# A change to a kernel

A Trainium2 kernel in raw Bass. Each change is traced through the code before it is run; then its result is given, and at the end why.

## The inputs

From the reference program:

~~~python
D_MODEL = 1024
BATCH = 1
SEQ = 256
DEPTH = 4
DEC_BATCH = 8
DEC_SEQ = 1
PAST_LEN = 256
PAGE_SIZE = 128
N_MIXERS = 3
N_RET_LAYERS = (DEPTH + 2) // 3
N_POOL_LAYERS = (DEPTH + 1) // 3
N_ATT_LAYERS = DEPTH // 3
RET_HEADS = 4
RET_DK = D_MODEL // RET_HEADS
RET_DV = 2 * D_MODEL // RET_HEADS
RET_CHUNK = 128
RET_IN = 2 * RET_HEADS * RET_DK + 2 * RET_HEADS * RET_DV
POOL_WINDOWS = (2, 4, 8, 16)
POOL_GROUPS = len(POOL_WINDOWS)
POOL_GW = D_MODEL // POOL_GROUPS
POOL_PREV = max(POOL_WINDOWS) - 1
ATT_GROUPS = ((128, 1), (512, 4), (2048, 16))
ATT_HEADS = 16
ATT_DH = D_MODEL // ATT_HEADS
ATT_IN = len(ATT_GROUPS) * 3 * ATT_HEADS * ATT_DH
FFN_HIDDEN = ((8 * D_MODEL + 3 * 256 - 1) // (3 * 256)) * 256
NORM_EPS = 1e-6
GN_EPS = 1e-5
NEG_INF = -1e30
kernel_name = 'hybrid_retention_pool_dilated_decoder_step'
_drawn_inputs = setup_inputs
def setup_inputs(seed: int = 0) -> dict:
    key = jax.random.key(seed)
    ks = jax.random.split(key, 16)
    d = D_MODEL
    def nrm(k, shape, scale=1.0):
        return jax.random.normal(k, shape, jnp.float32) * scale
    wb = [min(w, PAST_LEN) for (w, _) in ATT_GROUPS]
    return {
        'x_prompt': nrm(ks[0], (BATCH, SEQ, d)),
        'x_sample': nrm(ks[1], (DEC_BATCH, DEC_SEQ, d)),
        'state_ret': nrm(ks[2], (N_RET_LAYERS, DEC_BATCH, RET_HEADS, RET_DK, RET_DV)),
        'state_pool': nrm(ks[3], (N_POOL_LAYERS, DEC_BATCH, POOL_PREV, d)),
        'cache_kv_g0': nrm(ks[4], (N_ATT_LAYERS, DEC_BATCH, wb[0], 2, ATT_HEADS, ATT_DH)),
        'cache_kv_g1': nrm(ks[5], (N_ATT_LAYERS, DEC_BATCH, wb[1], 2, ATT_HEADS, ATT_DH)),
        'cache_kv_g2': nrm(ks[6], (N_ATT_LAYERS, DEC_BATCH, wb[2], 2, ATT_HEADS, ATT_DH)),
        'norm_gains': 1.0 + nrm(ks[7], (DEPTH, 4, d), 0.05),
        'w_in_ret': nrm(ks[8], (N_RET_LAYERS, d, RET_IN), d ** -0.5),
        'w_out_ret': nrm(ks[9], (N_RET_LAYERS, RET_HEADS * RET_DV, d), (RET_HEADS * RET_DV) ** -0.5),
        'w_grp_pool': nrm(ks[10], (N_POOL_LAYERS, POOL_GROUPS, POOL_GW, POOL_GW), POOL_GW ** -0.5),
        'scale_pool': 1.0 + nrm(ks[11], (N_POOL_LAYERS, d), 0.1),
        'w_in_attn': nrm(ks[12], (N_ATT_LAYERS, d, ATT_IN), d ** -0.5),
        'w_out_attn': nrm(ks[13], (N_ATT_LAYERS, d, d), d ** -0.5),
        'w_ffn_in': nrm(ks[14], (DEPTH, d, 2 * FFN_HIDDEN), d ** -0.5),
        'w_ffn_out': nrm(ks[15], (DEPTH, FFN_HIDDEN, d), FFN_HIDDEN ** -0.5),
    }
def setup_inputs(seed=0):
    import zlib
    import numpy as np
    out = dict(_drawn_inputs(seed))
    spreads = {}
    factors = {}
    for name, (base, spread) in spreads.items():
        noise = np.random.default_rng([zlib.crc32(name.encode()), seed]).standard_normal(out[name].shape)
        drawn = base * np.exp(spread * noise) if base else spread * noise
        out[name] = __import__('jax').numpy.asarray(drawn.astype(out[name].dtype))
    for name, factor in factors.items():
        out[name] = (out[name] * factor).astype(out[name].dtype)
    return out
~~~

## The kernel

This version passes the check below. Parts that the changes do not touch are left out, as marked.

~~~python
from contextlib import ExitStack
import numpy as np
import concourse.bass as bass
from concourse import mybir
F32 = mybir.dt.float32
F32R = mybir.dt.float32r
ALU = mybir.AluOpType
ACT = mybir.ActivationFunctionType
AX = mybir.AxisListType
P = 128
D = 1024
SEQ = 256
DECB = 8
T = SEQ + DECB
KD = D // P
# ... lines 16 to 18 left out
RH, RDK, RDV = 4, 256, 512
AH, ADH = 16, 64
# ... lines 21 to 25 left out
UC = 256
# ... lines 27 to 35 left out
def shape_tables():
# ... lines 37 to 57 left out
    at = 0
# ... lines 59 to 71 left out
    att[:, at + AH:at + 2 * AH] = b_new
    at += 2 * AH
    for b in range(DECB):
        for j, g in enumerate((1, 1, 1, 1, 2, 2, 0, 1)):
            att[[DECB * g + b, 32 + DECB * g + b], at + 8 * b + j] = 1.0
# ... lines 77 to 82 stand in the diff
     w_grp, scale_pool, w_in_attn, w_out_attn, w_ffn_in, w_ffn_out, t_base, t_ret, t_pool, t_att,
     y_prompt, y_sample, ret_p, ret_s, pool_p, pool_s, kv0_p, kv0_s, kv1_p, kv1_s, kv2_p, kv2_s) = io
    caches, kv_p, kv_s = (cache0, cache1, cache2), (kv0_p, kv1_p, kv2_p), (kv0_s, kv1_s, kv2_s)
    def rows(w):
        return w.rearrange("(k p) n -> p k n", p=P)
    units = []
    where = {}
    for sub in range(N_SUB):
        lay = sub // 2
        where[sub, "in"] = len(units)
        if sub % 2:
            wi, wo = rows(w_ffn_in[lay]), rows(w_ffn_out[lay])
# ... lines 95 to 101 left out
        elif lay % 3 == 0:
            wi, wo = rows(w_in_ret[lay // 3]), rows(w_out_ret[lay // 3])
            for h in range(RH):
                for c in (h * RDK, D + h * RDK, 2 * D + h * RDV, 2 * D + h * RDV + UC,
                          4 * D + h * RDV, 4 * D + h * RDV + UC):
                    units.append(wi[:, :, c:c + UC])
            where[sub, "out"] = len(units)
            for p, a in ((0, 0), (1, 0), (0, 8), (1, 8), (2, 0), (2, 8), (3, 0), (3, 8)):
                units.append(wo[:, a:a + 8, p * UC:(p + 1) * UC])
        elif lay % 3 == 1:
            where[sub, "out"] = len(units)
            for g in range(4):
                units.append(rows(w_grp[0, g]))
# ... lines 115 to 124 stand in the diff
    NU = len(units)
    size = [int(np.prod(u.shape[1:])) for u in units]
    on_pool = []
# ... lines 128 to 130 left out
        after = sub % 2 == 1 and sub // 2 % 3 == 0
# ... lines 132 to 155 left out
    def gn_cols(h, late=False):
# ... lines 157 to 164 left out
    with ctx:
        def sb(name, shape, dt=F32, stack=ctx):
            return stack.enter_context(nc.sbuf_tensor(name, shape, dt))
        def sem(name):
            return ctx.enter_context(nc.semaphore(name))
        acc = ctx.enter_context(nc.psum_tensor("acc", [P, 4, 512], F32))
        mix = ctx.enter_context(nc.psum_tensor("mix", [P, 4, 512], F32))
# ... lines 172 to 177 left out
        g_hi_all = sb("g_hi", [P, KD, T + DECB], F32R)
        g_lo_all = sb("g_lo", [P, KD, T + DECB], F32R)
        g_hi, g_lo = g_hi_all[:, :, 0:T], g_lo_all[:, :, 0:T]
# ... lines 181 to 258 left out
        sc = (sc0, sc1)
        TB = (tatt[:, 0:3 * P], tatt[:, 3 * P:6 * P])
# ... lines 261 to 268 stand in the diff
            return r
        SCORE = [blocks_at(n).get("score") for n in range(46)]
        TURN = [blocks_at(n).get("turn") for n in range(46)]
        VALUE = [blocks_at(n).get("value") for n in range(46)]
        def rows_scored(j):
            return 2 * (j // 3) + (j % 3 > 0)
        def rows_whole(j):
# ... lines 276 to 286 stand in the diff
        hi_split, lo_by_dve, lo_by_pool = sem("hi_split"), sem("lo_by_dve"), sem("lo_by_pool")
        unit_done, half_done, acc_read = sem("unit_done"), sem("half_done"), sem("acc_read")
# ... lines 289 to 319 left out
        row_turned, row_evac, kv_stored = sem("row_turned"), sem("row_evac"), sem("kv_stored")
# ... lines 321 to 323 left out
        sc_done, sc_biased, max_ready, p_exp, rl_ready, p_ready = (
            sem("sc_done"), sem("sc_biased"), sem("max_ready"), sem("p_exp"), sem("rl_ready"), sem("p_ready"))
        pt_done, pt_ready, pv_done, pv_read = sem("pt_done"), sem("pt_ready"), sem("pv_done"), sem("pv_read")
# ... lines 327 to 335 left out
        block = ctx.enter_context(nc.Block())
        @block.sync
        def _(sp):
            def cache_piece(quad, kv, g):
                buf, landed = ((kc, kc_in), (vc, vc_in))[kv]
                cols = slice(quad * UC, (quad + 1) * UC)
                if g == 0:
                    src = cache0[0].rearrange("b w t h e -> w b t (h e)")[:, :, kv, cols]
                    sp.dma_start(buf[:, :, 0, :], src).then_inc(landed, 16)
                elif g == 1:
                    src = cache1[0].rearrange("b (w s) t h e -> w b s t (h e)", s=4)[:, :, 0, kv, cols]
                    sp.dma_start(buf[0:64, :, 1, :], src).then_inc(landed, 16)
                else:
# ... lines 349 to 356 stand in the diff
                    src = avrow[:, quad % 2, g]
                    if g == 0:
# ... lines 359 to 361 left out
                    sp.dma_start(out, src).then_inc(row_stored[quad % 2], 16)
                sout = kv_s[g][0, :, 0].rearrange("b t h e -> b t (h e)")[:, kind - 1, cols]
                sp.dma_start(sout, srow[:, g, kind - 1, :]).then_inc(srow_stored[quad % 2], 16)
            sp.dma_start(x_rows[:, :, 0:D // 2], x_half[:, :, 0:D // 2]).then_inc(in_x, 16)
            for u in range(NU):
                n = u - where[ATT_SUB, "in"]
                if n == 3:
                    sp.wait_ge(cache_zeroed, 2)
# ... lines 370 to 389 stand in the diff
                    sp.wait_ge(lo_by_pool if on_pool[v] else lo_by_dve, lo_count[v])
                k = units[u].shape[1]
                sp.dma_start(raw[:, u % RAW, 0:k * UC].rearrange("p (k n) -> p k n", k=k), units[u])\
                    .then_inc(raw_landed[u % RAW], 16)
            for half in range(2):
                cols = slice(512 * half, 512 * half + 512)
                sp.wait_ge(fin_by_act, 2 * half + 2)
                sp.dma_start(y_sample.rearrange("b s d -> (b s) d")[:, cols], srows_out[:, cols]).then_inc(stored, 16)
                sp.wait_ge(fin_by_dve, half + 1)
                sp.dma_start(y_prompt[0].rearrange("(c p) d -> p c d", p=P)[:, :, cols], rows_out[:, :, cols])\
                    .then_inc(stored, 16)
            sp.wait_ge(stored, 64)
        @block.scalar
        def _(act):
# ... lines 404 to 411 left out
            def pre_norm(sub):
                kind = 0 if sub % 2 == 0 else 2
# ... lines 414 to 426 left out
                A(std[:], mix[:, 0, 0:T], ACT.Sqrt, bias=eps_rms, scale=1.0 / D).then_inc(std_ready, 1)
            def post_gain(sub, p):
                kind = 1 if sub % 2 == 0 else 3
# ... lines 430 to 433 left out
            def post_square(sub, p):
                pair = pair_at[sub, "out"] + p
                if p < 3:
                    act.wait_ge(acc_read, pair + 1)
# ... lines 438 to 440 left out
                else:
                    for t in range(2):
# ... lines 443 to 446 left out
                        A(sq[:, 6 + t, :], acc[:, 2 * (pair % 2) + t, 0:T], ACT.Square).then_inc(y_squared, 1)
            def root_table():
                A(warm[:], eps_rms, ACT.Sqrt)
            def post_std(sub):
                act.wait_ge(stat, 2 * sub + 2)
                A(std[:], mix[:, 0, 0:T], ACT.Sqrt, bias=eps_rms, scale=1.0 / D).then_inc(std_ready, 1)
                act.wait_ge(acc_read, pair_at[sub, "out"] + 4)
# ... lines 454 to 458 left out
            act.dma_start(x_rows[:, :, D // 2:D], x_half[:, :, D // 2:D]).then_inc(in_rest, 16)
            def first_norm():
                for k in range(KD):
                    act.wait_ge(init_read, k + 1)
                    A(g_hi[:, k, :], xT[:, k, :], ACT.Copy, scale=gains[:, k, 0:1]).then_inc(g_hi_ready, 1)
# ... lines 464 to 470 left out
                A(std[:], mix[:, 0, 0:T], ACT.Sqrt, bias=eps_rms, scale=1.0 / D).then_inc(std_ready, 1)
            def ret_mixer(sub):
                r = ret_subs.index(sub)
                u0 = where[sub, "in"]
                if r:
                    act.wait_ge(unit_done, u0)
# ... lines 477 to 506 left out
                def gn_square(h, late=False):
                    cols = gn_cols(h, late)
                    act.wait_ge(gn_cent, 5 * r + h + late + 1)
# ... lines 510 to 523 left out
                for h in range(RH):
                    gh, par = RH * r + h, h % 2
# ... lines 526 to 620 left out
            def ffn(sub):
                lay = sub // 2
                u0, uo = where[sub, "in"], where[sub, "out"]
                p0 = pair_at[sub, "in"]
                for j in range(KF // 2):
# ... lines 626 to 648 left out
                    act.wait_ge(acc_read, p0 + 2 * j + 1)
# ... lines 650 to 675 left out
            def att_mixer(sub):
                u0, p0, uo = where[sub, "in"], pair_at[sub, "in"], where[sub, "out"]
                act.wait_ge(cache_zeroed, 1)
# ... lines 679 to 685 stand in the diff
                    if kv == 0 and krows[0]:
                        act.wait_ge(kv_stored, 16 * krows[0])
                    if quad >= 2 and n % 6 == 0:
                        act.wait_ge(row_stored[par], 16 * 3 * (quad // 2))
                    if quad and n % 6 == 0:
                        act.wait_ge(srow_stored[1 - par], 16 * 6 * ((quad + 1) // 2))
                        act.wait_ge(new_k_in, 16 * 3 * quad)
                        act.wait_ge(new_v_in, 16 * 3 * quad)
                    A(dst, mix[:, 2, :].rearrange("p (c k) -> p c k", c=2), ACT.Copy)
                    A(srow[:, g, kv, :], mix[0:DECB, 3, 0:UC], ACT.Copy).then_inc(row_evac, 1)
                    if kv == 0:
                        act.wait_ge(row_evac, n + 1)
                    if kv:
                        return
                    cols = slice(quad * UC, (quad + 1) * UC)
                    out = kv_p[g][0, 0].rearrange("w t h e -> w t (h e)")[:, 0, cols]
                    if g == 0:
                        src = dst[:, 1, :]
                    else:
                        out, src = out.rearrange("(c p) n -> p c n", p=P), dst
                    act.dma_start(out, src).then_inc(kv_stored, 16)
                    krows[0] += 1
                def exps(j):
                    e = rows_scored(j)
                    act.wait_ge(max_ready, e + 1)
                    for x in range(2):
                        at = 2 * (e % 2) + x
# ... lines 713 to 715 left out
                def scaled(j):
                    e = rows_scored(j)
                    act.wait_ge(rl_ready, e + 1)
                    for x in range(2):
                        at = 2 * (e % 2) + x
                        rows = sc[e % 2][:, x].rearrange("p b n -> p (b n)")
                        ins = A(rows, rows, ACT.Copy, scale=rl[:, at:at + 1])
                    ins.then_inc(p_ready, 1)
                def turned_out(j):
                    act.wait_ge(pt_done, j + 1)
                    A(block_of(j), mix[:, 0:2, 0:3 * P], ACT.Copy).then_inc(pt_ready, 1)
                def decode(quad, s):
                    if s == 0:
                        act.wait_ge(qr_turned, quad + 1)
                        A(qs[0:3 * DECB, :], mix[0:3 * DECB, 2, 0:UC], ACT.Copy).then_inc(qs_hi, 1)
                    if s <= 3:
                        act.wait_ge(tab_att, 16)
                        if quad or s:
                            act.wait_ge(qb_done, 8 * quad + 2 * s)
                        at = 6 * P + 2 * AH + 16 * s
                        A(qsel[:].rearrange("p b (j r) -> p (b j) r", j=8),
                          tatt[:, at:at + 16].unsqueeze(2).broadcast_to([P, 16, 16]), ACT.Copy).then_inc(qsel_ready, 1)
                    if s == 5:
                        act.wait_ge(dmax_ready, quad + 1)
                        A(dP, mix[0:32, 2, 0:2 * P], ACT.Exp, bias=dst[:, 0:1], accum_out=dst[:, 1:2])\
                            .then_inc(dp_exp, 1)
                def decode_scaled(quad, s):
                    if s == 5:
# ... lines 744 to 750 stand in the diff
                        else:
                            act.wait_ge(qb_read, 8 * quad)
                    for g in range(3):
                        act.dma_start((kc, vc)[kv][NEW_ROW[g]:NEW_ROW[g] + 1, :, 1, :], srow[:, g, kv, :])\
                            .then_inc((new_k_in, new_v_in)[kv], 16)
                def ao_hi(k):
                    A(g_hi[:, k, :], y[:, k, :], ACT.Copy).then_inc(ao_hi_ready, 1)
                for n in range(36):
                    quad, s = n // 9, n % 9
                    if n and SCORE[n - 1] is not None and SCORE[n - 1] % 3 == 2:
# ... lines 761 to 801 stand in the diff
                act.wait_ge(dpv_read, 8)
                for k in (6, 7):
# ... lines 804 to 810 left out
                for par in range(2):
                    act.wait_ge(row_stored[par], 16 * 6)
                    act.wait_ge(srow_stored[par], 16 * 12)
# ... lines 814 to 827 left out
            for half in range(2):
# ... lines 829 to 832 left out
                A(srows_out[:, cols], acc[0:DECB, half, :], ACT.Copy).then_inc(fin_by_act, 1)
        @block.vector
        def _(dve):
# ... lines 836 to 853 left out
            def g_rest(sub, k):
                if sub == N_SUB:
                    return
                kind = 0 if sub % 2 == 0 else 2
                dve.wait_ge(g_hi_ready, gbase(sub) + k + 1)
                STT(g_lo[:, k, :], xT[:, k, :],
                    gains[:, k, 4 * (sub // 2) + kind:4 * (sub // 2) + kind + 1],
                    g_hi[:, k, :].bitcast(F32), ALU.mult, ALU.subtract).then_inc(g_lo_ready, 1)
# ... lines 862 to 874 left out
            def post_evac(sub, p, u):
# ... lines 876 to 878 left out
                pair = pair_at[sub, "out"] + p
                if p < 3:
                    dve.wait_ge(unit_done, u + 1)
                if p == 3:
# ... lines 883 to 885 left out
                    ins.then_inc(acc_read, 1)
                else:
                    src = mix[:, 2:4, 0:T] if p == 2 and sub in ret_subs else pair_bank(pair)
                    nc.vector.tensor_copy(y[:, 2 * p:2 * p + 2, :], src).then_inc(acc_read, 1)
# ... lines 890 to 892 left out
            def post_update(sub):
# ... lines 894 to 897 left out
                def scaled(a, b):
                    dve.wait_ge(y_gained, 4 * sub + a // 2 + 1)
                    done[a] = mark(TT(y[:, a:b, :], y[:, a:b, :], wide(rstd_post[:], b - a), ALU.mult))
# ... lines 901 to 937 left out
            def ret_mixer(sub):
                r = ret_subs.index(sub)
                u0 = where[sub, "in"]
# ... lines 941 to 1072 left out
            def pool_mixer(sub):
                u0, p0 = where[sub, "in"], pair_at[sub, "out"]
                def evac(g):
                    w = WINDOWS[g]
                    banks = acc[:, 2 * ((p0 + g) % 2):2 * ((p0 + g) % 2) + 2, :]
                    dve.wait_ge(unit_done, u0 + g + 1)
                    if g >= 2:
                        dve.wait_ge(pooled, g - 1)
                        dve.wait_ge(acc_read, p0 + g - 1)
                    link(TT(pad[:, g % 2, :, 16:], banks[:, :, 0:T], wide(rstd_pre[:], 2), ALU.mult))
                    STT(y[:, 2 * g:2 * g + 2, SEQ:T], pad[:, g % 2, :, 16 + SEQ:], 1.0 / w - 1.0,
                        banks[:, :, T:T + DECB], ALU.mult, ALU.add).then_inc(acc_read, 1)
# ... lines 1085 to 1111 left out
            def att_mixer(sub):
                u0, p0, uo = where[sub, "in"], pair_at[sub, "in"], where[sub, "out"]
# ... lines 1114 to 1120 left out
                def biased(j):
# ... lines 1122 to 1127 left out
                    ins.then_inc(sc_biased, 1)
                    dve.wait_ge(sc_biased, j + 1)
# ... lines 1130 to 1138 left out
                def inverse(j):
                    e, at = rows_scored(j), 2 * (j % 3 > 0)
                    dve.wait_ge(p_exp, e + 1)
                    nc.vector.reciprocal(rl[:, at:at + 2], lsum[:, at:at + 2]).then_inc(rl_ready, 1)
                def decode(q, s, parts=(0, 1)):
                    if s == 0 and 0 in parts:
                        dve.wait_ge(qs_hi, q + 1)
                        TT(qs[32:32 + 3 * DECB, :], mix[0:3 * DECB, 2, 0:UC], qs[0:3 * DECB, :].bitcast(F32),
                           ALU.subtract).then_inc(qs_ready, 1)
                    if s == 1 and 0 in parts:
                        dve.wait_ge(kc_in, 16 * 3 * (q + 1))
                        dve.wait_ge(new_k_in, 16 * 3 * (q + 1))
                    if 1 <= s <= 4:
                        for b in [2 * s - 2 + part for part in parts]:
                            dve.wait_ge(qb_done, 8 * q + b + 1)
                            TT(dprod, kc[:, b], mix[:, 2 + b % 2, :].rearrange("p (x n) -> p x n", x=2), ALU.mult)\
                                .then_inc(qb_read, 1)
                            dve.wait_ge(qb_read, 8 * q + b + 1)
                            ins = nc.vector.tensor_reduce(dS[:, :, b, :],
                                                          dprod.rearrange("p x (h e) -> p x h e", h=4),
                                                          AX.X, ALU.add)
                            if b < DECB - 1:
                                link(ins)
                            else:
                                ins.then_inc(ds_summed, 1)
                                dve.wait_ge(ds_summed, q + 1)
                    if s == 5 and 0 in parts:
                        dve.wait_ge(ds_turned, q + 1)
                        nc.vector.tensor_reduce(dst[:, 0:1], mix[0:32, 2, 0:2 * P], AX.X, ALU.max, negate=True)\
                            .then_inc(dmax_ready, 1)
                    if s == 6 and 0 in parts:
                        dve.wait_ge(vc_in, 16 * 3 * (q + 1))
                        dve.wait_ge(new_v_in, 16 * 3 * (q + 1))
                        dve.wait_ge(dpt_done, q + 1)
                        nc.vector.tensor_copy(sq[:, 7, 64:128], mix[:, 3, 2 * P:2 * P + 64])\
                            .then_inc(dpt_ready, 1)
                def decode_end(q, s):
                    if s == 5:
                        dve.wait_ge(dp_exp, q + 1)
                        nc.vector.reciprocal(dst[:, 2:3], dst[:, 1:2]).then_inc(drl_ready, 1)
                    if s == 7:
                        dve.wait_ge(dpv_done, 2 * q + 1)
                        nc.vector.tensor_copy(dprod, mix[:, 2, :].rearrange("p (x n) -> p x n", x=2))\
                            .then_inc(dpv_read, 1)
                    if s == 8:
                        dve.wait_ge(dpv_done, 2 * q + 2)
                        for half in range(2):
                            a = 64 * half
                            src = mix[a:a + 64, 3, :].rearrange("p (g t j r) -> p g t j r", g=2, t=2, j=4)
                            for t in range(2):
                                ins = nc.vector.tensor_copy(
                                    y[a:a + 64, 2 * q + t, SEQ:T].rearrange("p (g j) -> p g j", g=2),
                                    src[:, :, t, :, 2 * t + half])
                        ins.then_inc(dpv_read, 1)
                def ao_lo(k):
                    dve.wait_ge(ao_hi_ready, k + 1)
                    TT(g_lo[:, k, :], y[:, k, :], g_hi[:, k, :].bitcast(F32), ALU.subtract).then_inc(ao_lo_ready, 1)
                for n in range(36):
# ... lines 1197 to 1217 stand in the diff
                        nc.vector.tensor_copy(qstage.rearrange("p t (g b) -> p g t b", g=3),
                                              aq[:, par, :, :, SEQ:T]).then_inc(q_staged, 1)
                    if VALUE[n] is not None:
# ... lines 1221 to 1237 stand in the diff
                    ao_lo(k)
                for p in range(4):
                    lo(uo + p + 2)
                    post_evac(sub, p, uo + p)
            for sub in range(N_SUB):
                if sub % 2:
                    ffn(sub)
                elif sub == POOL_SUB:
# ... lines 1246 to 1256 left out
        def _(pool):
# ... lines 1258 to 1264 left out
            def ret_mixer(sub):
                r = ret_subs.index(sub)
                u0 = where[sub, "in"]
                if r:
                    pool.wait_ge(unit_done, u0)
# ... lines 1270 to 1285 left out
            def ffn(sub):
                lay = sub // 2
                u0 = where[sub, "in"]
# ... lines 1289 to 1303 left out
            for sub in range(N_SUB):
# ... lines 1305 to 1309 left out
                elif sub == ATT_SUB:
# ... lines 1311 to 1317 left out
                    def sample_bias(q):
                        pool.wait_ge(ds_summed, q + 1)
                        TT(dS, dS, dbias[:, :, 4 * q:4 * q + 4].unsqueeze(2).broadcast_to([P, 2, DECB, 4]),
# ... lines 1321 to 1328 stand in the diff
                else:
                    ret_mixer(sub)
        @block.tensor
        def _(pe):
            MM, TR = nc.tensor.matmul, nc.tensor.transpose
            def proj(u, pair, x_hi, x_lo, ks, first=True, last=True, ready=None, at=0,
                     done=1, between=(), banks=None):
                between = dict(enumerate(between))
                def part_over(j, k):
                    if k == len(ks) - 1 and ready is None and between.get(j):
                        between[j]()
                pe.wait_ge(hi_split, u + 1)
                if banks is None:
                    banks = [acc[:, 2 * (pair % 2) + t, 0:T] for t in range(2)]
                    if first and pair >= 2:
                        pe.wait_ge(acc_read, pair - 1)
                order = [(t, k) for t in range(2) for k in range(len(ks))]
                if ready is not None:
                    order = [(t, k) for k in range(len(ks)) for t in range(2)]
                for t, k in order:
                    if ready is not None and t == 0:
                        ready(ks[k])
                    o = (at + k) * UC + t * P
                    out, wh = banks[t], w_hi[:, u % SPL, o:o + P]
                    MM(out, wh, x_hi[:, ks[k], :], start=first and k == 0, stop=False)
                    MM(out, wh, x_lo[:, ks[k], :], start=False, stop=False)
                    part_over(t, k)
                pe.wait_ge(lo_by_pool if on_pool[u] else lo_by_dve, lo_count[u])
                for t, k in order:
                    o = (at + k) * UC + t * P
                    ins = MM(banks[t], w_lo[:, u % SPL, o:o + P], x_hi[:, ks[k], :],
                             start=False, stop=last and k == len(ks) - 1)
                    if t == 0:
                        part_over(2, k)
                if done:
                    ins.then_inc(unit_done, done)
            def proj_two(sub):
                u, pair = where[sub, "in"], pair_at[sub, "in"]
                pe.wait_ge(hi_split, u + 2)
                if pair:
                    pe.wait_ge(acc_read, pair)
                def halves(i, k):
                    for t in range(2):
                        at = k * UC + t * P
# ... lines 1373 to 1398 left out
            def proj_last(u, pair, x_hi, x_lo, ks, first):
                pe.wait_ge(hi_split, u + 1)
                pe.wait_ge(lo_by_pool if on_pool[u] else lo_by_dve, lo_count[u])
                if first:
                    pe.wait_ge(acc_read, pair - 1)
# ... lines 1404 to 1413 left out
            def column_sums(parts, signal):
                for j, (src, wait) in enumerate(parts):
# ... lines 1416 to 1433 left out
            KK = list(range(KD))
# ... lines 1435 to 1465 left out
            def ret_mixer(sub):
# ... lines 1467 to 1514 left out
                for h in range(RH):
                    gh, par = RH * r + h, h % 2
                    ub, pb = u0 + 6 * h, pair_at[sub, "in"] + 6 * h
                    for s in range(6):
# ... lines 1519 to 1550 left out
                        if s == 4:
                            pe.wait_ge(acc_read, pb + 4)
# ... lines 1553 to 1589 left out
                proj(uo, po, ro_hi, ro_lo, first_half, last=False,
                     between=(lambda: sample(24), lambda: second(25, gn_mean), lambda: sample(26)))
                sample(27)
                proj(uo + 1, po + 1, ro_hi, ro_lo, first_half, last=False,
                     between=(lambda: sample(28), lambda: second(29, gn_variance), lambda: sample(30)))
                pe.wait_ge(ro_lo_ready, 5 * r + 3)
                proj(uo + 2, po, ro_hi, ro_lo, pieces[0], first=False, last=False, done=0,
                     between=(None, lambda: sample(31)))
                proj(uo + 3, po + 1, ro_hi, ro_lo, pieces[0], first=False, last=False, done=0,
                     between=(lambda: query(30), None, lambda: query(31)))
                pe.wait_ge(st_updated, 32 * (r + 1))
                third = [mix[:, 2 + t, 0:T] for t in range(2)]
                proj(uo + 4, po + 2, ro_hi, ro_lo, first_half, last=False, done=0, banks=third,
                     between=(lambda: turn_samples(RH * r + 3), lambda: gn_mean(3, True),
# ... lines 1604 to 1610 left out
            def ffn(sub):
                lay = sub // 2
                u0, uo = where[sub, "in"], where[sub, "out"]
                p0, po = pair_at[sub, "in"], pair_at[sub, "out"]
# ... lines 1615 to 1631 left out
            def pool_mixer(sub):
                u0, p0 = where[sub, "in"], pair_at[sub, "out"]
                def group(g):
                    u, pair, width = u0 + g, p0 + g, T + DECB
                    pe.wait_ge(hi_split, u + 1)
                    pe.wait_ge(acc_read, pair - 1)
# ... lines 1638 to 1654 left out
                column_sums([(sq[:, k, :], (x_squared, 4 * sub + k // 2 + 1)) for k in range(KD)], stat)
                group(2)
                group(3)
# ... lines 1658 to 1669 stand in the diff
                    elif s <= 4:
                        pe.wait_ge(qb_read, 8 * q + 2 * s)
                    elif s == 5:
                        pe.wait_ge(dp_exp, q + 1)
                    elif s == 6:
                        pe.wait_ge(dpt_ready, q + 1)
# ... lines 1676 to 1682 stand in the diff
                    for t in range(2):
                        for c in range(2):
                            TR(mix[:, 2, c * UC + t * P:c * UC + (t + 1) * P], src[:, t, c * P:(c + 1) * P], ident)
                        ins = TR(mix[0:DECB, 3, t * P:(t + 1) * P], src[:, t, SEQ:T], ident)
                    ins.then_inc(row_turned, 1)
                    turned[0] += 1
# ... lines 1689 to 1695 stand in the diff
                    blocks = [(kb, g) for kb in range(e % 2 + 1) for g in range(3)]
                    for n, (kb, g) in enumerate(blocks):
                        for x in range(2):
                            a = t * P + 64 * x
                            ins = MM(mix[64 * x:64 * x + 64, 1, 3 * P:4 * P], avrow[:, quad % 2, g, kb, a:a + 64],
                                     sc[e % 2][:, x, kb, g * P:(g + 1) * P], start=(n == 0),
                                     stop=(n == len(blocks) - 1), tile_position=(0, 64 * x))
                    ins.then_inc(pv_done, 1)
                    valued[0] += 1
                def turn_probs(j):
                    pe.wait_ge(p_ready, rows_scored(j) + 1)
                    if j:
                        pe.wait_ge(pt_ready, j)
                    for x in range(2):
                        if x and valued[0]:
                            pe.wait_ge(pv_read, valued[0])
# ... lines 1712 to 1722 stand in the diff
                    for g in range(3):
                        for x in range(2):
# ... lines 1725 to 1729 left out
                    scored[0] += 1
                def decode(q, s, parts=(0, 1)):
# ... lines 1732 to 1757 left out
                    if s == 7:
# ... lines 1759 to 1766 left out
                        if 1 in parts:
                            ins.then_inc(dpv_done, 1)
                    if s == 8 and 0 in parts:
                        pe.wait_ge(dpv_read, 2 * q + 1)
                        for half in range(2):
                            for t in range(2):
                                at = (2 * half + t) * P
                                ins = TR(mix[:, 3, at:at + P], dprod[:, half, t * P:(t + 1) * P], ident)
                        ins.then_inc(dpv_done, 1)
# ... lines 1776 to 1791 stand in the diff
                    if VALUE[n] is not None and VALUE[n] % 3 == 2 and TURN[n] is not None and SCORE[n] is not None:
                        scores(SCORE[n])
                        turn_probs(TURN[n])
                    else:
                        if TURN[n] is not None:
                            turn_probs(TURN[n])
                        if SCORE[n] is not None:
                            scores(SCORE[n])
                def out_part(p, ks, last=False):
                    u, pair = uo + p, po + p
                    pe.wait_ge(hi_split, u + 1)
                    pe.wait_ge(lo_by_pool if on_pool[u] else lo_by_dve, lo_count[u])
                    pe.wait_ge(acc_read, pair - 1)
                    for k in ks:
                        ao_wait(k)
                        for t in range(2):
                            out, at = acc[:, 2 * (pair % 2) + t, 0:T], k * UC + t * P
                            wh = w_hi[:, u % SPL, at:at + P]
                            MM(out, wh, g_hi[:, k, :], start=(k == 0), stop=False)
                            MM(out, wh, g_lo[:, k, :], start=False, stop=False)
                        for t in range(2):
                            at = k * UC + t * P
                            ins = MM(acc[:, 2 * (pair % 2) + t, 0:T], w_lo[:, u % SPL, at:at + P], g_hi[:, k, :],
                                     start=False, stop=(k == KD - 1))
# ... lines 1816 to 1832 stand in the diff
                        scores(SCORE[n])
                    if TURN[n] is not None:
                        turn_probs(TURN[n])
                decode_read(3, 8)
                pe.wait_ge(sc_biased, 24)
# ... lines 1838 to 1840 left out
                proj(uo + 2, po + 2, g_hi, g_lo, KK)
                proj_last(uo + 3, po + 3, g_hi, g_lo, KK, first=True)
# ... lines 1843 to 1871 left out
def kernel(**inputs):
# ... lines 1873 to 1878 left out
    for name, a in named:
        arrays[f"in_{name}_dram"] = a
        args.append(nc.dram_tensor(f"in_{name}_dram", a.shape, mybir.dt.from_np(a.dtype), kind="ExternalInput").ap())
    for i, shape in enumerate(_OUTS):
        args.append(nc.dram_tensor(f"out_{i}_dram", shape, F32, kind="ExternalOutput").ap())
# ... lines 1884 to 1886 left out
~~~

## The check

Each version is built for the chip and then run in the instruction-level simulator with its race detector on. The run must end, and the outputs must be finite and agree with the reference within bounds. A version can fail by a data race, a semaphore race, a deadlock, NaN or inf, wrong values, a read of memory that it has not written, or a refusal by the build. The simulator fills memory that was never written with NaN and refuses most reads of bytes that still belong to an earlier tile.

## Change 1, to the kernel above

~~~diff
--- before.py
+++ after.py
@@ -77,6 +77,8 @@
     return base, ret, pool, att
 RET_TAB = 2 * RH * P + 2 * RH + DECB
 NEW_ROW = (96, 112, 80)
+QUAD_UNITS = ((0, 0), (0, 1), (1, 0), (1, 1), (2, 0), (2, 1), (0, 2), (1, 2), (2, 2))
+ROW_UNITS = (1, 3, 5, 6, 7, 8)
 ATT_TAB = 6 * P + 2 * AH + 8 * DECB
 def trunk(nc, io):
     (x_prompt, x_sample, state_ret, state_pool, cache0, cache1, cache2, gains_d, w_in_ret, w_out_ret,
@@ -115,10 +117,9 @@
         else:
             wi, wo = rows(w_in_attn[0]), rows(w_out_attn[0])
             for quad in range(4):
-                for g in range(3):
-                    for kind in range(3):
-                        c = (g * 3 + kind) * D + quad * UC
-                        units.append(wi[:, :, c:c + UC])
+                for g, kind in QUAD_UNITS:
+                    c = (g * 3 + kind) * D + quad * UC
+                    units.append(wi[:, :, c:c + UC])
             where[sub, "out"] = len(units)
             for p in range(4):
                 units.append(wo[:, :, p * UC:(p + 1) * UC])
@@ -261,8 +262,8 @@
         def blocks_at(n):
             r = {}
             for pair in range(8):
-                at = 8 + 9 * (pair // 2) + 4 * (pair % 2)
-                for block, (score, turn, value) in enumerate(((0, 1, 2), (1, 3, None), (2, 4, 5))):
+                at = 6 + 9 * (pair // 2) + 4 * (pair % 2)
+                for block, (score, turn, value) in enumerate(((0, 1, 2 if pair % 2 else 4), (1, 3, None), (2, 4, 5))):
                     for key, when in (("score", score), ("turn", turn), ("value", value)):
                         if when is not None and n == at + when:
                             r[key] = 3 * pair + block
@@ -276,11 +277,15 @@
             return j is not None and j % 3 != 1
         def block_of(j):
             return sc[j % 3 > 0][:, :, j % 3 == 2, :]
+        def row_at(m):
+            return 6 * (m // 9) + ROW_UNITS.index(m % 9) if m >= 0 and m % 9 in ROW_UNITS else None
+        def decode_at(n):
+            return divmod(n - 7, 9) if n >= 7 else None
         def out_k_at(n):
-            return {38: 0, 39: 1, 40: 2, 41: 3, 43: 4, 44: 5}.get(n)
+            return {37: 0, 38: 1, 39: 2, 40: 3, 41: 4, 42: 5}.get(n)
         def scores_in(i):
             late = (pair_at[ATT_SUB, "out"] + 1) % 2
-            return mix[:, 2:4, 0:3 * P] if i <= 18 else acc[:, 2 * late:2 * late + 2, 0:3 * P]
+            return mix[:, 2:4, 0:3 * P] if i <= 20 else acc[:, 2 * late:2 * late + 2, 0:3 * P]
         dbias = tatt[:, 6 * P:6 * P + 2 * AH].rearrange("p (x h) -> p x h", x=2)
         in_x, in_rest, in_tab = sem("in_x"), sem("in_rest"), sem("in_tab")
         raw_landed = [sem(f"raw_landed{i}") for i in range(RAW)]
@@ -349,8 +354,9 @@
                     src = cache2[0].rearrange("b (w s) t h e -> w b s t (h e)", s=16)[:, :, 0, kv, cols]
                     sp.dma_start(buf[64:80, :, 1, :], src).then_inc(landed, 16)
             def att_rows(m):
-                quad, g, kind = m // 9, m % 9 // 3, m % 3
-                sp.wait_ge(row_evac, 2 * (m // 3) + kind)
+                quad = m // 9
+                g, kind = QUAD_UNITS[m % 9]
+                sp.wait_ge(row_evac, row_at(m) + 1)
                 cols = slice(quad * UC, (quad + 1) * UC)
                 if kind == 2:
                     out = kv_p[g][0, 0].rearrange("w t h e -> w t (h e)")[:, 1, cols]
@@ -370,20 +376,20 @@
                 if 0 <= n <= 41:
                     if n % 9 in (3, 4, 5) and n < 9:
                         cache_piece(0, 0, n - 3)
-                    elif n >= 17 and (n + 1) % 9 < 3:
-                        quad, g = (n + 1) // 9 - 1, (n + 1) % 9
+                    elif n >= 15 and (n + 3) % 9 < 3:
+                        quad, g = (n + 3) // 9 - 1, (n + 3) % 9
                         if g == 0:
                             sp.wait_ge(qb_read, 8 * quad)
                         cache_piece(quad, 0, g)
                     if n in (7, 8, 9):
                         cache_piece(0, 1, n - 7)
-                    elif n >= 21 and (n - 3) % 9 < 3:
-                        quad, g = (n - 3) // 9 - 1, (n - 3) % 9
+                    elif n >= 19 and (n - 1) % 9 < 3:
+                        quad, g = (n - 1) // 9 - 1, (n - 1) % 9
                         if g == 0:
                             sp.wait_ge(dpv_read, 2 * quad)
                         cache_piece(quad, 1, g)
                     for m in range(34, 36) if n == 39 else range(n - 5, min(n - 4, 34)):
-                        if m >= 0 and m % 3:
+                        if row_at(m) is not None:
                             att_rows(m)
                 if u >= RAW:
                     v = u - RAW
@@ -679,7 +685,7 @@
                 act.dma_start(tatt[:], t_att).then_inc(tab_att, 16)
                 krows = [0]
                 def row_out(n):
-                    quad, g, kv = n // 6, n // 2 % 3, n % 2
+                    quad, kv, g = n // 6, n % 6 // 3, n % 3
                     par = quad % 2
                     act.wait_ge(row_turned, n + 1)
                     dst = avrow[:, par, g] if kv else akrow
@@ -744,7 +750,7 @@
                         act.wait_ge(drl_ready, quad + 1)
                         A(dP, dP, ACT.Copy, scale=dst[:, 2:3]).then_inc(dp_ready, 1)
                 def new_rows(quad, kv):
-                    act.wait_ge(row_evac, 6 * quad + 5 + kv)
+                    act.wait_ge(row_evac, 6 * quad + 3 + 3 * kv)
                     if quad:
                         if kv:
                             act.wait_ge(dpv_read, 2 * quad)
@@ -761,41 +767,41 @@
                         scaled(SCORE[n - 1])
                     if n:
                         hi(u0 + n + 2)
-                    if quad:
-                        decode(quad - 1, s)
+                    if decode_at(n):
+                        decode(*decode_at(n))
                     if n and SCORE[n - 1] is not None and SCORE[n - 1] % 3 == 0:
                         scaled(SCORE[n - 1])
-                    if n and (n - 1) % 3:
-                        row_out(2 * ((n - 1) // 3) + (n - 1) % 3 - 1)
-                    if s == 8:
+                    if row_at(n - 1) is not None:
+                        row_out(row_at(n - 1))
+                    if s == 7:
                         new_rows(quad, 0)
                     if quad and s == 0:
                         new_rows(quad - 1, 1)
                     if TURN[n] is not None:
                         turned_out(TURN[n])
-                    if quad:
-                        decode_scaled(quad - 1, s)
+                    if decode_at(n):
+                        decode_scaled(*decode_at(n))
                     if rows_whole(SCORE[n]):
                         exps(SCORE[n])
-                scaled(18)
+                scaled(20)
                 row_out(23)
-                for n in range(36, 45):
+                for n in range(36, 43):
                     if rows_whole(SCORE[n]):
                         exps(SCORE[n])
-                    decode(3, n - 36)
+                    decode(3, n - 34)
                     if n == 36:
                         new_rows(3, 1)
                         act.wait_ge(unit_done, u0 + 36)
                         act.wait_ge(pv_read, 12)
                         act.wait_ge(dpv_read, 6)
-                    decode_scaled(3, n - 36)
+                    decode_scaled(3, n - 34)
                     if rows_whole(SCORE[n]):
                         scaled(SCORE[n])
                     if 36 <= n < 42:
                         ao_hi(n - 36)
                     if TURN[n] is not None:
                         turned_out(TURN[n])
-                    if n == 43:
+                    if n == 41:
                         hi(uo + 2)
                 act.wait_ge(kv_stored, 16 * 12)
                 act.wait_ge(pv_read, 16)
@@ -1197,21 +1203,24 @@
                     quad, s = n // 9, n % 9
                     if n and rows_whole(SCORE[n - 1]):
                         inverse(SCORE[n - 1])
-                    if quad:
-                        decode(quad - 1, s)
+                    if decode_at(n):
+                        decode(*decode_at(n))
                     if n:
                         lo(u0 + n + 2)
-                    if quad:
-                        decode_end(quad - 1, s)
-                    par, g, kind = quad % 2, s // 3, s % 3
+                    if decode_at(n):
+                        decode_end(*decode_at(n))
+                    par = quad % 2
+                    g, kind = QUAD_UNITS[s]
                     dve.wait_ge(unit_done, u0 + n + 1)
+                    if s in (7, 8):
+                        dve.wait_ge(row_turned, row_at(n))
                     if kind == 0:
                         STT(aq[:, par, g], pair_bank(p0 + n), ADH ** -0.5, wide(rstd_pre[:], 2),
                             ALU.mult, ALU.mult).then_inc(acc_read, 1)
                     else:
                         TT(ak[:, par, g] if kind == 1 else av, pair_bank(p0 + n),
                            wide(rstd_pre[:], 2), ALU.mult).then_inc(acc_read, 1)
-                    if s == 7:
+                    if s == 5:
                         dve.wait_ge(acc_read, p0 + n)
                         if quad:
                             dve.wait_ge(qr_turned, quad)
@@ -1221,17 +1230,17 @@
                         pv_evac(VALUE[n])
                     if SCORE[n] is not None:
                         biased(SCORE[n])
-                inverse(18)
-                for n in range(36, 45):
+                inverse(20)
+                for n in range(36, 43):
                     if SCORE[n] is not None:
                         biased(SCORE[n])
-                    decode(3, n - 36, (0,))
+                    decode(3, n - 34, (0,))
                     if rows_whole(SCORE[n]):
                         inverse(SCORE[n])
-                    decode(3, n - 36, (1,))
+                    decode(3, n - 34, (1,))
                     if VALUE[n] is not None:
                         pv_evac(VALUE[n])
-                    decode_end(3, n - 36)
+                    decode_end(3, n - 34)
                     if 36 <= n < 42:
                         ao_lo(n - 36)
                 for k in (6, 7):
@@ -1321,8 +1330,8 @@
                            ALU.add).then_inc(ds_ready, 1)
                     for n in range(36):
                         lo(where[sub, "in"] + n + 2)
-                        if n % 9 == 4 and n > 9:
-                            sample_bias(n // 9 - 1)
+                        if decode_at(n) and decode_at(n)[1] == 4:
+                            sample_bias(decode_at(n)[0])
                     sample_bias(3)
                     for p in range(4):
                         lo(where[sub, "out"] + p + 2)
@@ -1658,12 +1667,12 @@
             def att_mixer(sub):
                 u0, p0 = where[sub, "in"], pair_at[sub, "in"]
                 uo, po = where[sub, "out"], pair_at[sub, "out"]
-                turned, scored, valued = [0], [0], [0]
+                turned, scored, valued, probs = [0], [0], [0], [0]
                 def banks_free():
                     if turned[0]:
                         pe.wait_ge(row_evac, turned[0])
                     if scored[0]:
-                        pe.wait_ge(sc_biased, min(scored[0], 19))
+                        pe.wait_ge(sc_biased, min(scored[0], 21))
                 def decode_read(q, s):
                     if s == 0:
                         pe.wait_ge(qs_ready, q + 1)
@@ -1676,7 +1685,8 @@
                     else:
                         pe.wait_ge(dpv_read, 2 * q + s - 6)
                 def turn_rows(m):
-                    quad, g, kind = m // 9, m % 9 // 3, m % 3
+                    quad = m // 9
+                    g, kind = QUAD_UNITS[m % 9]
                     src = ak[:, quad % 2, g] if kind == 1 else av
                     pe.wait_ge(acc_read, p0 + m + 1)
                     banks_free()
@@ -1689,7 +1699,7 @@
                 def values(j):
                     e = rows_scored(j)
                     quad, t = e // 4, e % 4 // 2
-                    pe.wait_ge(pt_ready, j + 1)
+                    pe.wait_ge(pt_ready, probs[0])
                     if e:
                         pe.wait_ge(pv_read, e)
                     pe.wait_ge(row_evac, 6 * (quad + 1))
@@ -1712,11 +1722,12 @@
                         for g in range(3):
                             ins = TR(mix[:, x, g * P:(g + 1) * P], block_of(j)[:, x, g * P:(g + 1) * P], ident)
                     ins.then_inc(pt_done, 1)
+                    probs[0] += 1
                 def scores(j):
                     quad, t, c, kb = j // 6, j // 3 % 2, j % 3 > 0, j % 3 == 2
-                    if j <= 18:
+                    if j <= 20:
                         banks_free()
-                        pe.wait_ge(acc_read, p0 + 9 * quad + 8)
+                        pe.wait_ge(acc_read, p0 + 9 * quad + 6)
                     else:
                         pe.wait_ge(acc_read, p0 + 36)
                         pe.wait_ge(sc_biased, j)
@@ -1776,16 +1787,19 @@
                 def ao_wait(k):
                     pe.wait_ge(ao_lo_ready, k + 1)
                 for n in range(36):
-                    quad, s = n // 9, n % 9
                     if n == 0:
                         proj_two(sub)
                     elif n > 1:
-                        split = (lambda: decode(quad - 1, s, (0,)), lambda: decode(quad - 1, s, (1,)))
-                        proj(u0 + n, p0 + n, g_hi, g_lo, KK,
-                             between=split if quad and s >= 7 else (lambda: decode(quad - 1, s),) if quad else ())
-                    if quad:
-                        decode_read(quad - 1, s)
-                    if n and (n - 1) % 3:
+                        parts = ()
+                        if decode_at(n):
+                            q, s = decode_at(n)
+                            parts = (lambda: decode(q, s),)
+                            if s >= 7:
+                                parts = (lambda: decode(q, s, (0,)), lambda: decode(q, s, (1,)))
+                        proj(u0 + n, p0 + n, g_hi, g_lo, KK, between=parts)
+                    if decode_at(n):
+                        decode_read(*decode_at(n))
+                    if row_at(n - 1) is not None:
                         turn_rows(n - 1)
                     if VALUE[n] is not None:
                         values(VALUE[n])
@@ -1816,17 +1830,18 @@
                     if last:
                         ins.then_inc(unit_done, 1)
                 turn_rows(35)
-                for n in range(36, 45):
-                    held = VALUE[n] is not None and VALUE[n] % 3 == 2
+                for n in range(36, 43):
+                    step = n - 34
+                    held = VALUE[n] is not None and SCORE[n] is not None and (VALUE[n] % 3 > 0) == (SCORE[n] % 3 > 0)
                     if SCORE[n] is not None and not held:
                         scores(SCORE[n])
                     if n > 36:
-                        decode_read(3, n - 37)
-                    decode(3, n - 36, (0,) if n >= 43 else (0, 1))
+                        decode_read(3, step - 1)
+                    decode(3, step, (0,) if step >= 7 else (0, 1))
                     if out_k_at(n) is not None:
                         out_part(0, [out_k_at(n)])
-                    if n >= 43:
-                        decode(3, n - 36, (1,))
+                    if step >= 7:
+                        decode(3, step, (1,))
                     if VALUE[n] is not None:
                         values(VALUE[n])
                     if SCORE[n] is not None and held:
~~~

### Trace

1. Hunks in order.
 - `QUAD_UNITS` and `ROW_UNITS` are added, and the 36 attention units are reordered per quad to q0 k0 q1 k1 q2 k2 v0 v1 v2.
 - `blocks_at`: base 8 becomes 6, and the value of block 0 in even pairs moves from +2 to +4.
 - `row_at`, `decode_at`, `out_k_at` and `scores_in` (limit 18 to 20, mix or acc banks).
 - SP: `att_rows` and the cache pieces (kc, vc) move.
 - ACT: `row_out`, `new_rows`, decode offsets and tail 36..42.
 - DVE: decode offsets, a new wait on `row_turned`, staging at s=5, and the tail.
 - Pool: `sample_bias` steps.
 - PE: `banks_free` limit 21, `turn_rows`, `values` on `probs[0]`, `scores` on +6, decode split, tail and `held`.

2. Row numbering. `row_at` gives m=1,3,5,6,7,8 the values 0..5, then m=10 gives 6. `row_out` decodes n as kv=`n % 6 // 3`, g=`n % 3`: 0,1,2 are K of g 0,1,2 and 3,4,5 are V. `QUAD_UNITS` agrees. PE `turn_rows(n - 1)` and ACT `row_out(row_at(n - 1))` run at the same steps. Closed.

3. `av` is one buffer and V now comes at s=6,7,8 in a row. Does DVE overwrite av before PE turns it? PE turns unit n-1 only after proj(n), so `unit_done` alone would not protect it. The new `dve.wait_ge(row_turned, row_at(n))` at s=7 asks for 4 turned rows (0..3, the last being m=6); at s=8 it asks for 5. Exact. For s=6, the last V was turned at PE step 9q, long before the awaited `unit_done` of unit 9q+6.

4. Does that wait deadlock? At n=7 PE does proj(7), `decode_read(0,0)` (wait `qs_ready` 1), then turn_rows(6). `qs_ready` comes from DVE `decode(0,0)`, earlier in DVE step 7. `banks_free` needs row_evac 3 (ACT step 6) and sc_biased 1 (DVE step 6). At n=8 it needs row_evac 4, which is ACT step 7 after `scaled(0)`; that needs `inverse(0)`, first in DVE step 7. `decode_read(0,1)` needs qb_read 2, from DVE decode before the wait. No cycle.

5. Query staging at s=5: aq is written at s=0,2,4, and `dve.wait_ge(acc_read, p0 + n)` with n=5 covers units 0..4. The decode of quad q starts at n=9q+7, later. `qr_turned` for the old quad comes at 9(q-1)+7. Closed.

6. Scores of quad q start at n=9q+6 and wait `acc_read` p0+9q+6, covering units 0..5: every q and k. ak and aq alternate on `quad % 2`; the last score of the quad is at 9q+12 and the overwrite begins at 9q+18. Closed.

7. Block table, quad 0: scores 0..5 at n=6,7,8,10,11,12; turns at 7,9,10,11,13,14; values 0,2,3,5 at 10,11,12,15. No key collides; quad 1 starts at 15. Values(0) waits row_evac 6, given by ACT step 9. In the old place, n=8, it would have hung; the +4 avoids this. Values run in the order e=0,1,2,3, so `pv_read` e is met.

8. Late values: is sc0 overwritten by score 3? At n=10 PE issues values(0), turn_probs(2), scores(3). The Trainium skill says matmuls start and complete in program order, so the scores(3) completion that feeds `biased(3)` follows the reads; DVE also runs `pv_evac` before `biased`. At n=11 values(2), scores(4), turn_probs(3) protects sc1 likewise. At n=12 value 3 precedes score 5. At n=15 value 5 precedes score 6, and score 7 into sc1 is at 16.

9. Mix bank 1 holds turned probabilities (cols 0:3P) and values (3P:4P). Values(0) at n=10 comes after turn 1, which ACT may still be reading. The skill says a collision goes by bank and quadrant, whatever the columns. `pe.wait_ge(pt_ready, probs[0])` waits 2 there, all turns issued so far. A following turn of x=1 waits `pv_read` for valued[0]. Closed.

10. Cache pieces. K quad 1 at SP n=15 waits qb_read 8, made at DVE step 11; the consumer is at 17. Quads 2 and 3 come at 24 and 33. V quad 1 at 19 waits dpv_read 2 (step 15); quad 3 at 37..39 with dpv_read 6 (step 33), waited for in tail n=40. Quad 0 K is loaded at 3..5 and used at 8; V is loaded at 7..9 and waited for at 13. All shifts match the decode shift of 2.

11. `new_rows(quad,0)` at s=7 waits row_evac 6q+3, K rows done at steps 2,4,6; qb_read 8q comes from step 9q+2. `new_rows(quad-1,1)` at 9q waits row_evac 6q, just issued by `row_out`; its dpv_read comes from step 9q-3.

12. srow reuse: row_out(6q) at ACT step 9q+2 waits all six stores of the previous quad. The last, att_rows(9q-1), is issued at SP n=9q+4, before unit 9q+4 loads; ACT takes hi(9q+4) earlier in that same step, and the row_evac 6q that SP needs came at step 9q. No cycle.

13. Pool: sample_bias(0..2) at n=11,20,29 matches DVE s=4; sample_bias(3) follows the loop. Closed.

14. Tail scores. Pair 6 scores 18..20 fall at 33..35, so the mix limit of 20 and `min(..., 21)` fit. Pair 7 scores at 37..39 go to acc. Values 18,20,21,23 are at 37,38,39,42. `held` is true at 37 and 38 (same sc buffer) and false at 39, where score 23 writes sc1 and value 21 reads sc0; value 20 on sc1 was at 38.

15. Tail order on three engines. n=37: PE decode(3,3) uses the qsel made by ACT at 36; out_part 0 needs ao_lo(0) from 36; values(18) needs pt_ready 20 from 36; then scores(21). DVE `biased(21)` and ACT `exps(21)` stand first in their steps and depend on nothing later. turn_probs(20) needs p_ready 14, from `scaled(20)` after the loop, and `pv_evac(18)`. n=39: scores(23) first, wait sc_biased 23 met. n=42: value 23 with pt_ready 24, decode 8. Closed.

16. Output: chunks 0..5 need pv_read 12 and dpv_read 6; their last producers are at step 33. out_k at 37+k follows ao_lo at 36+k. g_hi is overwritten only after `unit_done` u0+36.

17. Lambdas over q and s are called inside the same iteration's proj. The start of PE decode, `biased` and the on_pool list are left out; the shift of decode leans on them, and nothing printed contradicts them.

18. Weighing: no fault is found. The riskiest new access is the back-to-back write of av at s=7,8, closed by `dve.wait_ge(row_turned, row_at(n))`; next is the delayed values(0) in bank 1, closed by `probs[0]`. The forecast is a pass, with some doubt for unprinted waits.

Verdict before the run: it passes the check (chance of passing: 84 in 100).

### Result

The version passed the check. It also gave the right result on a Trainium2 chip.

## Why change 1 passed

A near version failed with a data race:

~~~text
PsumBankConflict: PSUM bank conflict (core 0): PE WRITE(mix) and the earlier Activation READ(mix) both use PSUM bank 5, partitions 0-31, and nothing orders them: the earlier instruction is Activation instruction #512 and engine PE is only synchronized with Activation instructions through #508.
Prior Instruction I-1784 : ACT Activation wait:S[pt_done]>=2 out=[dt.float32@sc1_set:[[1536, 128], [768, 2], [1, 384]]] in=[dt.float32@mix_set:[[2048, 128], [512, 2], [1, 384]], 0, 1, 0] func=ActivationFunctionType.Copy  update:S[pt_ready]++1
[cut]
~~~

From that version to this one:

~~~diff
--- before.py
+++ after.py
@@ -1668,5 +1668,5 @@
                 u0, p0 = where[sub, "in"], pair_at[sub, "in"]
                 uo, po = where[sub, "out"], pair_at[sub, "out"]
-                turned, scored, valued = [0], [0], [0]
+                turned, scored, valued, probs = [0], [0], [0], [0]
                 def banks_free():
                     if turned[0]:
@@ -1700,5 +1700,5 @@
                     e = rows_scored(j)
                     quad, t = e // 4, e % 4 // 2
-                    pe.wait_ge(pt_ready, j + 1)
+                    pe.wait_ge(pt_ready, probs[0])
                     if e:
                         pe.wait_ge(pv_read, e)
@@ -1723,4 +1723,5 @@
                             ins = TR(mix[:, x, g * P:(g + 1) * P], block_of(j)[:, x, g * P:(g + 1) * P], ident)
                     ins.then_inc(pt_done, 1)
+                    probs[0] += 1
                 def scores(j):
                     quad, t, c, kb = j // 6, j // 3 % 2, j % 3 > 0, j % 3 == 2
@@ -1832,8 +1833,5 @@
                 for n in range(36, 43):
                     step = n - 34
-                    waits_turn = VALUE[n] is not None and VALUE[n] == TURN[n - 1]
-                    held = waits_turn and VALUE[n] % 3 == 2
-                    if VALUE[n] is not None and not waits_turn:
-                        values(VALUE[n])
+                    held = VALUE[n] is not None and SCORE[n] is not None and (VALUE[n] % 3 > 0) == (SCORE[n] % 3 > 0)
                     if SCORE[n] is not None and not held:
                         scores(SCORE[n])
@@ -1845,5 +1843,5 @@
                     if step >= 7:
                         decode(3, step, (1,))
-                    if waits_turn:
+                    if VALUE[n] is not None:
                         values(VALUE[n])
                     if SCORE[n] is not None and held:
~~~

The easiest place to break was the delayed block-0 value of even pairs. `values(0)` now runs at n=10, after `turn_probs(0)` at 7 and `turn_probs(1)` at 9. Its output `mix[..., 1, 3 * P:4 * P]` shares a bank with the columns that `turned_out(1)` reads through `mix[:, 0:2, 0:3 * P]`. A wait of `j + 1` = 1 covers only turn 0. `probs[0]` is 2 there, so `pe.wait_ge(pt_ready, probs[0])` covers both evacuations. The wait on row_evac 6 does not help: on ACT, `row_out(5)` precedes `turned_out(1)` in step 9.

The near version waited on `j + 1`. Its message shows the ACT copy with `wait:S[pt_done]>=2` reading two mix banks into sc1, which is `turned_out(1)`, unordered with a PE write in bank 5. The message does not print the PE instruction; `values(0)` is the likely one. In the old schedule value 0 came at +2 and turn 1 at +3, so `j + 1` equalled all turns issued. The deciding rule, two engines in one PSUM bank and quadrant need an order whatever the columns, is in the message and in the Trainium skill's page "PSUM — Partial Sum Buffer". The new reuse of `av` is separately closed by `dve.wait_ge(row_turned, row_at(n))`.

The trace in hindsight. The forecast was right. Step 9 decided it: it placed `values(0)` after turn 1, named the shared bank and counted `probs[0]` as 2, the exact count that the near version lacked. Step 3 closed the `av` reuse with row counts 4 and 5, and step 7 rightly found that value 0 at n=8 would hang on row_evac 6. Step 17 rested on left-out lines: PE `decode`, part of `biased` and the `on_pool` list. Step 15 leaned on the same PE `decode` for the use of `qsel`. The simulator pass settles those doubts for the checker, and the chip run gave the right result.

To carry over. When a schedule change moves a PSUM write behind later transposes into the same bank, recount the wait on the reader's semaphore against all transposes issued so far. A count tied to the consumed block, such as `j + 1`, covers only the turns up to that block.
